# A change to a kernel

A Trainium2 kernel in Tile. Each change is traced through the code before it is run; then its result is given, and at the end why.

## The inputs

From the reference program:

~~~python
D_MODEL = 1024
BATCH = 1
SEQ = 512
DEPTH = 2
DEC_BATCH = 8
DEC_SEQ = 8
PAST_LEN = 4096
PAGE_SIZE = 128
D_RNN = D_MODEL
N_RNN_BLOCKS = 16
RNN_BLOCK = D_RNN // N_RNN_BLOCKS
CONV_A_WIDTH = 4
C_LRU = 8.0
D_SC = D_MODEL
CONV_B_WIDTH = 3
PROJ_COLS = D_RNN + 3 * D_SC + 2 * D_MODEL
N_KEYS = 128
N_EXPERTS = N_KEYS * N_KEYS
PEER_HEADS = 8
D_KEY = 256
D_KEY_HALF = D_KEY // 2
TOPK = 16
PEER_BLOCK = 128
EPS = 1e-6
kernel_name = "hybrid_rglru_shortconv_peer_step"
_drawn_inputs = setup_inputs
def setup_inputs(seed: int = 0) -> dict:
    key = jax.random.key(seed)
    ks = jax.random.split(key, 32)
    D = D_MODEL
    f32 = jnp.float32
    def nrm(k, shape, s):
        return jax.random.normal(k, shape, f32) * s
    a0 = jax.random.uniform(ks[18], (DEPTH, D_RNN), f32, 0.9, 0.999)
    a_base = a0 ** (1.0 / C_LRU)
    rg_lambda = jnp.log(a_base) - jnp.log1p(-a_base)
    return {
        'x_prompt': nrm(ks[0], (BATCH, SEQ, D), 1.0),
        'x_sample': nrm(ks[1], (DEC_BATCH, DEC_SEQ, D), 1.0),
        'c_prompt': nrm(ks[2], (BATCH, D), 1.0),
        'c_sample': nrm(ks[3], (DEC_BATCH, D), 1.0),
        'state_conv_a': nrm(ks[4], (DEPTH, DEC_BATCH, CONV_A_WIDTH - 1, D_RNN), 1.0),
        'state_h': nrm(ks[5], (DEPTH, DEC_BATCH, D_RNN), 0.5),
        'state_conv_b': nrm(ks[6], (DEPTH, DEC_BATCH, CONV_B_WIDTH - 1, D_SC), 1.0),
        'w_ada': nrm(ks[7], (DEPTH, D, 6 * D), 0.5 * D ** -0.5),
        'b_ada': nrm(ks[8], (DEPTH, 6 * D), 0.02),
        'norm1': 1.0 + nrm(ks[9], (DEPTH, D), 0.02),
        'norm2': 1.0 + nrm(ks[10], (DEPTH, D), 0.02),
        'w_in': nrm(ks[11], (DEPTH, D, PROJ_COLS), D ** -0.5),
        'conv_a_w': nrm(ks[12], (DEPTH, CONV_A_WIDTH, D_RNN), CONV_A_WIDTH ** -0.5),
        'conv_a_b': nrm(ks[13], (DEPTH, D_RNN), 0.02),
        'rg_w_a': nrm(ks[14], (DEPTH, N_RNN_BLOCKS, RNN_BLOCK, RNN_BLOCK), RNN_BLOCK ** -0.5),
        'rg_b_a': nrm(ks[15], (DEPTH, D_RNN), 0.02),
        'rg_w_x': nrm(ks[16], (DEPTH, N_RNN_BLOCKS, RNN_BLOCK, RNN_BLOCK), RNN_BLOCK ** -0.5),
        'rg_b_x': nrm(ks[17], (DEPTH, D_RNN), 0.02),
        'rg_lambda': rg_lambda,
        'conv_b_w': nrm(ks[19], (DEPTH, CONV_B_WIDTH, D_SC), CONV_B_WIDTH ** -0.5),
        'w_out': nrm(ks[20], (DEPTH, D, D), D ** -0.5),
        'peer_w_q': nrm(ks[21], (DEPTH, D, PEER_HEADS * D_KEY), D ** -0.5),
        'peer_sub_keys': nrm(ks[22], (DEPTH, PEER_HEADS, 2, N_KEYS, D_KEY_HALF), D_KEY_HALF ** -0.5),
        'peer_u': nrm(ks[23], (DEPTH, N_EXPERTS, D), D ** -0.5),
        'peer_v': nrm(ks[24], (DEPTH, N_EXPERTS, D), 0.5 * PEER_HEADS ** -0.5),
        'final_norm': 1.0 + nrm(ks[25], (D,), 0.02),
    }
def setup_inputs(seed=0):
    import zlib
    import numpy as np
    out = dict(_drawn_inputs(seed))
    spreads = {}
    factors = {'norm2': 5.873, 'rg_b_a': 8.0, 'rg_b_x': 6.534, 'final_norm': 2.788}
    for name, (base, spread) in spreads.items():
        noise = np.random.default_rng([zlib.crc32(name.encode()), seed]).standard_normal(out[name].shape)
        drawn = base * np.exp(spread * noise) if base else spread * noise
        out[name] = __import__('jax').numpy.asarray(drawn.astype(out[name].dtype))
    for name, factor in factors.items():
        out[name] = (out[name] * factor).astype(out[name].dtype)
    return out
~~~

## The kernel

This version passes the check below. Parts that the changes do not touch are left out, as marked.

~~~python
from contextlib import ExitStack
import numpy as np
import concourse.bass as bass
import concourse.tile as tile
from concourse import mybir
from concourse.masks import make_identity
from concourse._compat import with_exitstack
# ... lines 8 to 13 stand in the diff
ALU = mybir.AluOpType
AX = mybir.AxisListType
P = 128
L = 2
D = 1024
KT = D // P
NP = 512
SB, ST = 8, 8
NS = SB * ST
T = NP + NS
TH = T // 2
NSEQ = 1 + SB
NEXP = 16384
TD = 384
NT = TD // P
NG = (T - TD) // 64
NA = 96
GI = 8
# ... lines 32 to 37 stand in the diff
                rgwa, rgwx, bufa, h0, bufb, uT, utab, vtab, o_y, o_ca, o_h, o_cb):
    nc = tc.nc
    V, S, G, PE, SY = nc.vector, nc.scalar, nc.gpsimd, nc.tensor, nc.sync
    cp = ctx.enter_context(tc.tile_pool(name="cp", bufs=1))
    st = ctx.enter_context(tc.tile_pool(name="st", bufs=3))
    ps = ctx.enter_context(tc.tile_pool(name="ps", bufs=2, space=bass.MemoryType.PSUM))
    dr = ctx.enter_context(tc.tile_pool(name="dr", bufs=1, space=bass.MemoryType.DRAM))
    def big(name):
        return ps.tile([P, 2, 512], F32, tag="big", bufs=3, name=name)
    def small(name, shape=(P, 512)):
        return ps.tile(list(shape), F32, tag="small", bufs=2, name=name)
    x = cp.tile([P, KT, T], F32, name="x")
    cs = cp.tile([P, KT, NSEQ], F32, name="cs")
# ... lines 51 to 53 left out
    ident = cp.tile([P, P], F32, name="ident")
    make_identity(nc, ident)
    eye2 = cp.tile([P, 64], F32, name="eye2")
    V.tensor_tensor(out=eye2, in0=ident[:, 0:64], in1=ident[:, 64:128], op=ALU.add)
    ones = cp.tile([P, P], F32, name="ones")
    G.memset(ones, 1.0 / D)
    eps = cp.tile([P, 1], F32, name="eps")
    G.memset(eps, EPS)
    iota = cp.tile([P, P], F32, name="iota")
# ... lines 63 to 76 stand in the diff
        SY.dma_start(raw, src)
        return raw
    def mm_tokens(out, hi, lo, xh, xl):
        for k in range(KT):
            w = slice(k * P, (k + 1) * P)
            for (a, b) in ((hi, xh), (hi, xl), (lo, xh)):
                for q in range(2):
                    PE.matmul(out[:, q, 0:TH], a[:, w], b[:, k, q * TH:(q + 1) * TH],
                              start=(k == 0 and a is hi and b is xh), stop=(k == KT - 1 and a is lo))
    def view2(ap):
        return ap.rearrange("p (q t) -> p q t", q=2)
    def load_vecs(l):
# ... lines 89 to 107 stand in the diff
                            op=ALU.add)
        return mod
    def rstd_of(pool, nm):
        pv = big(f"pv{nm}")
        for k in range(KT):
            sq = pool.tile([P, T], F32, tag="sq", bufs=2, name=f"sq{nm}_{k}")
            S.activation(sq, x[:, k, :], AF.Square)
            for q in range(2):
                PE.matmul(pv[:, q, 0:TH], ones, sq[:, q * TH:(q + 1) * TH], start=(k == 0), stop=(k == KT - 1))
        sd = pool.tile([P, T], F32, tag="sd", bufs=1, name=f"sd{nm}")
        rs = pool.tile([P, T], F32, tag="rs", bufs=1, name=f"rs{nm}")
        for q in range(2):
# ... lines 120 to 126 stand in the diff
                               op0=ALU.add, op1=ALU.mult)
        B = mod[:, part * KT:(part + 1) * KT, :]
        rs = rstd_of(pool, nm)
        for k in range(KT):
            tmp = pool.tile([P, T], F32, tag="nt", bufs=2, name=f"nt{nm}_{k}")
            V.scalar_tensor_tensor(out=tmp[:, 0:NP], in0=x[:, k, 0:NP], scalar=A[:, k, 0:1], in1=rs[:, 0:NP],
                                   op0=ALU.mult, op1=ALU.mult)
            ts = pool.tile([P, NS], F32, tag="nts", bufs=2, name=f"nts{nm}_{k}")
            G.tensor_tensor(out=ts, in0=x[:, k, NP:T], in1=rs[:, NP:T], op=ALU.mult)
            t3 = ts.rearrange("p (b t) -> p b t", b=SB)
            G.tensor_tensor(out=t3, in0=t3, in1=A[:, k, 1:NSEQ].unsqueeze(2).to_broadcast([P, SB, ST]), op=ALU.mult)
# ... lines 138 to 147 stand in the diff
            mgl = mh.tile([P, KT, T], F32R, name="mgl")
            with tc.tile_pool(name=f"mx{l}", bufs=1) as mx:
                mixer_in(l, vt, mod, mx, mgh, mgl)
            g1 = mod[:, 2 * KT:3 * KT, :]
            for pr in range(KT // 2):
                raw = load_pair(wout[l, pr], f"wo{l}_{pr}")
                for u in range(2):
                    k = 2 * pr + u
                    hi, lo = split_blk(raw[:, u, :], f"wo{l}_{k}")
# ... lines 157 to 159 left out
    def residual(pool, nm, k, po, g):
        V.scalar_tensor_tensor(out=x[:, k, 0:TH], in0=po[:, 0, 0:TH], scalar=g[:, k, 0:1], in1=x[:, k, 0:TH],
                               op0=ALU.mult, op1=ALU.add)
        V.scalar_tensor_tensor(out=x[:, k, TH:NP], in0=po[:, 1, 0:NP - TH], scalar=g[:, k, 0:1],
                               in1=x[:, k, TH:NP], op0=ALU.mult, op1=ALU.add)
        tmp = pool.tile([P, NS], F32, tag="rsd", bufs=2, name=f"rsd{nm}")
        V.tensor_tensor(out=tmp.rearrange("p (b t) -> p b t", b=SB),
                        in0=po[:, 1, NP - TH:TH].rearrange("p (b t) -> p b t", b=SB),
                        in1=g[:, k, 1:NSEQ].unsqueeze(2).to_broadcast([P, SB, ST]), op=ALU.mult)
        V.tensor_tensor(out=x[:, k, NP:T], in0=x[:, k, NP:T], in1=tmp, op=ALU.add)
    def mixer_in(l, vt, mod, mx, mgh, mgl):
        hnh = mx.tile([P, KT, T], F32R, name="hnh")
        hnl = mx.tile([P, KT, T], F32R, name="hnl")
# ... lines 173 to 182 left out
        for t_, d_ in ((rga, rgwa), (rgx, rgwx)):
# ... lines 184 to 195 left out
        V.scalar_tensor_tensor(out=e, in0=lam, scalar=-1.0, in1=lam, op0=ALU.mult, op1=ALU.min)
        S.activation(e, e, AF.Exp)
        V.tensor_scalar(out=z, in0=e, scalar1=2.0, scalar2=None, op0=ALU.add)
        V.reciprocal(z, z)
        V.tensor_tensor(out=z, in0=z, in1=e, op=ALU.mult)
        V.tensor_tensor(out=z2, in0=z, in1=z, op=ALU.mult)
        V.memset(cc, 1.0 / 19.0)
        for n in (17, 15, 13, 11, 9, 7, 5, 3, 1):
            V.tensor_tensor(out=cc, in0=cc, in1=z2, op=ALU.mult)
            V.tensor_scalar(out=cc, in0=cc, scalar1=1.0 / n, scalar2=None, op0=ALU.add)
        V.tensor_tensor(out=cc, in0=cc, in1=z, op=ALU.mult)
        V.tensor_scalar(out=z, in0=lam, scalar1=-1.0, scalar2=0.0, op0=ALU.mult, op1=ALU.max)
# ... lines 208 to 214 stand in the diff
            blks = []
            for pr in range(3):
                raw = load_pair(win[l, 3 * c + pr], f"wi{l}_{c}_{pr}")
                blks += [raw[:, 0, :], raw[:, 1, :]]
            def proj(g):
                hi, lo = split_blk(blks[g], f"wi{l}_{c}_{g}")
# ... lines 221 to 226 stand in the diff
            xs = mx.tile([P, SB, ST + 3], F32, tag="xs", bufs=1, name=f"xs{l}_{c}")
            G.memset(xp[:, 0:3], 0.0)
            G.tensor_copy(xs[:, :, 0:3], ba[:, c])
            pa = proj(0)
            S.activation(xp[:, 3:3 + TH], pa[:, 0, 0:TH], AF.Copy)
            S.activation(xp[:, 3 + TH:3 + NP], pa[:, 1, 0:NP - TH], AF.Copy)
            S.activation(xs[:, :, 3:3 + ST], pa[:, 1, NP - TH:TH].rearrange("p (b t) -> p b t", b=SB), AF.Copy)
            G.tensor_copy(ca_o[:, c, 0, :], xp[:, NP:NP + 3])
# ... lines 235 to 251 left out
            for (o, w, b) in ((r, rga, O_RBA), (gi, rgx, O_RBX)):
                for q in range(2):
                    pg = small(f"pg{l}_{c}_{b}_{q}")
# ... lines 255 to 306 left out
            S.activation(mgh[:, c, :], yb, AF.Copy)
            V.tensor_tensor(out=mgl[:, c, :], in0=yb, in1=mgh[:, c, :].bitcast(F32), op=ALU.subtract)
        SY.dma_start(o_ca[l], ca_o)
        SY.dma_start(o_h[l], h_o)
        SY.dma_start(o_cb[l], cb_o)
    def peer(l, vt, mod):
        g2 = mod[:, 5 * KT:6 * KT, :]
# ... lines 314 to 326 stand in the diff
                    w = slice(k * P, (k + 1) * P)
                    for (a, b) in ((hi, h2h), (hi, h2l), (lo, h2h)):
# ... lines 329 to 394 stand in the diff
        V.max(out=sv[:, 0:8], in_=sc)
        V.max_index(out=si[:, 0:8], in_max=sv[:, 0:8], in_values=sc)
        s2 = pool.tile([P, P], F32, tag="s2", bufs=2, name=f"s2{nm}")
# ... lines 398 to 406 stand in the diff
                        in1=sv4[:, :, 1, :].unsqueeze(2).to_broadcast([P, nh, 16, 16]), op=ALU.add)
        fv = pool.tile([P, nh, 16], F32, tag="fv", bufs=2, name=f"fv{nm}")
        fi = pool.tile([P, nh, 16], U32, tag="fi", bufs=2, name=f"fi{nm}")
        for h in range(nh):
            V.max(out=fv[:, h, 0:8], in_=cand[:, h, :])
            V.max_index(out=fi[:, h, 0:8], in_max=fv[:, h, 0:8], in_values=cand[:, h, :])
            c2 = pool.tile([P, 256], F32, tag="c2", bufs=2, name=f"c2{nm}_{h}")
            V.match_replace(out=c2, in_to_replace=fv[:, h, 0:8], in_values=cand[:, h, :], imm_value=NEG)
            V.max(out=fv[:, h, 8:16], in_=c2)
            V.max_index(out=fi[:, h, 8:16], in_max=fv[:, h, 8:16], in_values=c2)
        ex = pool.tile([P, nh, 16], F32, tag="ex", bufs=1, name=f"ex{nm}")
        sm = pool.tile([P, nh], F32, tag="sm", bufs=1, name=f"sm{nm}")
        V.tensor_tensor(out=ex, in0=fv, in1=fv[:, :, 0:1].to_broadcast([P, nh, 16]), op=ALU.subtract)
# ... lines 420 to 429 stand in the diff
            if a == 0:
                V.tensor_scalar(out=pi, in0=fi, scalar1=4, scalar2=None, op0=ALU.logical_shift_right)
            else:
                V.tensor_scalar(out=pi, in0=fi, scalar1=15, scalar2=None, op0=ALU.bitwise_and)
            V.tensor_copy(pf, pi)
            eq = pool.tile([P, n, 16], BF16, tag="eq", bufs=1, name=f"eq{nm}_{a}")
# ... lines 436 to 518 stand in the diff
            raw = load_pair(uT[l, pr], f"u{l}_{pr}")
# ... lines 520 to 535 stand in the diff
    def phase_b(l, pb, g2, gd, ad, u_mm, pump):
        pv = [big(f"pvo{l}_{t}") for t in range(NT)]
        order = list(range(NA, P, GI)) + list(range(0, NA, GI))
        nblk = 0
        for i0 in order:
# ... lines 541 to 544 left out
            if i0 < NA:
                at = pb.tile([P, GI, TD], F32, tag="at", bufs=2, name=f"at{l}_{i0}")
                for n in range(GI // 2):
                    SY.dma_start(at[:, 2 * n:2 * n + 2, :], ad[i0 // 2 + n])
            for pr in range(GI // 2):
                vraw = load_pair(vtab[l * NEXP + (i0 + 2 * pr) * P:l * NEXP + (i0 + 2 * pr + 2) * P, :]
                                 .rearrange("(a j) d -> j a d", a=2), f"v{l}_{i0}_{pr}")
                uraw = load_pair(uT[l, i0 // 2 + pr], f"ub{l}_{i0}_{pr}") if at is None else None
# ... lines 553 to 565 stand in the diff
                    V.tensor_tensor(out=w.rearrange("p (n t) -> p n t", t=16),
                                    in0=act.rearrange("p (n t) -> p n t", t=16), in1=gt[:, :, i - i0, :], op=ALU.mult)
                    S.activation(wh, w, AF.Copy)
                    V.tensor_tensor(out=wl, in0=w, in1=wh.bitcast(F32), op=ALU.subtract)
                    for t in range(NT):
                        tk = slice(t * P, (t + 1) * P)
                        for (a, b) in ((wh, vh), (wh, vl), (wl, vh)):
                            for q in range(2):
                                PE.matmul(pv[t][:, q, :], a[:, tk], b[:, q * 512:(q + 1) * 512],
# ... lines 575 to 581 stand in the diff
            S.activation(yt.rearrange("p (q n) -> p q n", q=2), pv[t], AF.Copy)
            for q in range(2):
                pt = small(f"pyt{l}_{t}_{q}")
                for kk in range(4):
                    k = 4 * q + kk
                    PE.transpose(pt[:, kk * P:(kk + 1) * P], yt[:, k * P:(k + 1) * P], ident)
                for kk in range(4):
                    k = 4 * q + kk
# ... lines 590 to 598 stand in the diff
        rs = rstd_of(fp, "f")
        for k in range(KT):
            y = fp.tile([P, T], F32, tag="y", bufs=3, name=f"y{k}")
            V.scalar_tensor_tensor(out=y, in0=x[:, k, :], scalar=fn[:, k:k + 1], in1=rs, op0=ALU.mult, op1=ALU.mult)
            SY.dma_start(o_y[:, k, :], y)
# ... lines 604 to 607 left out
def _layout(i):
# ... lines 609 to 615 left out
    def pm(v, lead=()):
# ... lines 617 to 640 left out
def kernel(**inputs):
# ... lines 642 to 645 left out
    for name, a in _layout(inputs).items():
        arrays[f"in_{name}_dram"] = a
        args.append(nc.dram_tensor(f"in_{name}_dram", a.shape, mybir.dt.from_np(a.dtype), kind="ExternalInput").ap())
    for n, shape in enumerate(_OUTS):
        args.append(nc.dram_tensor(f"out_{n}_dram", shape, F32, kind="ExternalOutput").ap())
# ... lines 651 to 661 left out
~~~

## The check

Each version is built for the chip and then run in the instruction-level simulator with its race detector on. The run must end, and the outputs must be finite and agree with the reference within bounds. A version can fail by a data race, a semaphore race, a deadlock, NaN or inf, wrong values, a read of memory that it has not written, or a refusal by the build. The simulator fills memory that was never written with NaN and refuses most reads of bytes that still belong to an earlier tile. Tile gives a tile its slot at its first write; tiles of one tag take their slots in the order in which the code first writes them, while other ready work may be reordered; a deadlock over slots is found when the kernel is built.

## Change 1, to the kernel above

~~~diff
--- before.py
+++ after.py
@@ -8,6 +8,7 @@
 F32 = mybir.dt.float32
 F32R = mybir.dt.float32r
 BF16 = mybir.dt.bfloat16
+F16 = mybir.dt.float16
 I32 = mybir.dt.int32
 U32 = mybir.dt.uint32
 AF = mybir.ActivationFunctionType
@@ -32,6 +33,11 @@
 NCH = TD // 16
 EPS = 1e-6
 NEG = -3.0e38
+GS = 16384.0
+ROWS = 5
+SHARE_A, SHARE_B = 0.4, 0.3
+BP = (1, 1)
+QPUMP, APUMP, BPUMP = 16, 4, 3
 O_BADA, O_N1, O_N2, O_CAB, O_RBA, O_RBX, O_LAM, O_CAW, O_CBW, NV = 0, 48, 56, 64, 72, 80, 88, 96, 128, 152
 @with_exitstack
 def hybrid_step(ctx: ExitStack, tc: tile.TileContext, xT, cT, wada, vecs, fnorm, win, wout, wq, subk,
@@ -63,14 +69,24 @@
     G.iota(iota, pattern=[[1, P]], base=0, channel_multiplier=0, allow_small_or_imprecise_dtypes=True)
     io16 = cp.tile([P, 16], BF16, name="io16")
     V.tensor_copy(io16, iota[:, 0:16])
+    chl = cp.tile([P, KT, 2 * NSEQ], F32R, name="chl")
+    S.activation(chl[:, :, 0:NSEQ], cs, AF.Copy)
+    V.tensor_tensor(out=chl[:, :, NSEQ:2 * NSEQ], in0=cs, in1=chl[:, :, 0:NSEQ].bitcast(F32), op=ALU.subtract)
+    sel = cp.tile([2 * NSEQ, NSEQ], F32, name="sel")
+    V.tensor_tensor(out=sel, in0=ident[0:2 * NSEQ, 0:NSEQ], in1=ident[0:2 * NSEQ, NSEQ:2 * NSEQ], op=ALU.add)
     fn = cp.tile([P, KT], F32, name="fn")
     SY.dma_start(fn, fnorm)
-    lo_turn = [0]
-    def split_blk(raw, nm):
+    turn = [0.0]
+    def split_blk(raw, nm, pool_share=0.0):
         hi = st.tile([P, D], F32R, tag="hi", name=f"hi_{nm}")
         lo = st.tile([P, D], F32R, tag="lo", name=f"lo_{nm}")
         S.activation(hi, raw, AF.Copy)
-        V.tensor_tensor(out=lo, in0=raw, in1=hi.bitcast(F32), op=ALU.subtract)
+        turn[0] += pool_share
+        e = V
+        if turn[0] >= 1.0:
+            turn[0] -= 1.0
+            e = G
+        e.tensor_tensor(out=lo, in0=raw, in1=hi.bitcast(F32), op=ALU.subtract)
         return hi, lo
     def load_pair(src, nm):
         raw = st.tile([P, 2, D], F32, tag="raw", bufs=3, name=f"raw_{nm}")
@@ -89,19 +105,26 @@
         vt = cp.tile([P, NV], F32, tag="vecs", bufs=2, name=f"vecs{l}")
         SY.dma_start(vt, vecs[l])
         return vt
-    def ada(l, vt):
-        mod = cp.tile([P, 48, NSEQ], F32, tag="mod", bufs=2, name=f"mod{l}")
-        for ch in range(24):
+    mods = {}
+    def ada(l, vt, chunks):
+        if l not in mods:
+            mods[l] = cp.tile([P, 48, NSEQ], F32, tag="mod", bufs=2, name=f"mod{l}")
+        mod = mods[l]
+        for ch in chunks:
             raw = load_pair(wada[l, ch], f"ada{l}_{ch}")
-            wv = raw.rearrange("p a b -> p (a b)").rearrange("p (k n) -> p k n", k=KT)
+            hl = [split_blk(raw[:, u, :], f"ada{l}_{ch}_{u}", 0.34) for u in range(2)]
             pm = small(f"pm{l}_{ch}")
             for k in range(KT):
-                PE.matmul(pm[0:NSEQ, 0:256], cs[:, k, :], wv[:, k, :], start=(k == 0), stop=(k == KT - 1))
-            ms = cp.tile([NSEQ, 256], F32, tag="ms", bufs=2, name=f"ms{l}_{ch}")
-            S.activation(ms, pm[0:NSEQ, 0:256], AF.Copy)
+                hi, lo = hl[k // 4]
+                w = slice((k % 4) * 256, (k % 4 + 1) * 256)
+                for z in (hi, lo):
+                    PE.matmul(pm[0:2 * NSEQ, 0:256], chl[:, k, :], z[:, w], start=(k == 0 and z is hi),
+                              stop=(k == KT - 1 and z is lo))
+            ms = cp.tile([2 * NSEQ, 256], F32, tag="ms", bufs=2, name=f"ms{l}_{ch}")
+            S.activation(ms, pm[0:2 * NSEQ, 0:256], AF.Copy)
             pt = small(f"pt{l}_{ch}")
             for q in range(2):
-                PE.transpose(pt[:, q * 16:q * 16 + NSEQ], ms[:, q * P:(q + 1) * P], ident[0:NSEQ, 0:NSEQ])
+                PE.matmul(pt[:, q * 16:q * 16 + NSEQ], ms[:, q * P:(q + 1) * P], sel, start=True, stop=True)
             V.tensor_tensor(out=mod[:, 2 * ch:2 * ch + 2, :],
                             in0=pt[:, 0:32].rearrange("p (q s) -> p q s", q=2)[:, :, 0:NSEQ],
                             in1=vt[:, O_BADA + 2 * ch:O_BADA + 2 * ch + 2].unsqueeze(2).to_broadcast([P, 2, NSEQ]),
@@ -120,7 +143,7 @@
             S.activation(sd[:, q * TH:(q + 1) * TH], pv[:, q, 0:TH], AF.Sqrt, bias=eps[:, 0:1])
             V.reciprocal(rs[:, q * TH:(q + 1) * TH], sd[:, q * TH:(q + 1) * TH])
         return rs
-    def norm_mod(pool, mod, nrm, part, nm, xh, xl, keep=None):
+    def norm_mod(pool, mod, nrm, part, nm, put):
         A = pool.tile([P, KT, NSEQ], F32, tag="A", bufs=1, name=f"A{nm}")
         sc = mod[:, (part + 1) * KT:(part + 2) * KT, :]
         V.scalar_tensor_tensor(out=A, in0=sc, scalar=1.0, in1=nrm.unsqueeze(2).to_broadcast([P, KT, NSEQ]),
@@ -138,10 +161,7 @@
             G.tensor_tensor(out=tmp[:, NP:T].rearrange("p (b t) -> p b t", b=SB), in0=t3,
                             in1=B[:, k, 1:NSEQ].unsqueeze(2).to_broadcast([P, SB, ST]), op=ALU.add)
             S.activation(tmp[:, 0:NP], tmp[:, 0:NP], AF.Identity, bias=B[:, k, 0:1])
-            S.activation(xh[:, k, :], tmp, AF.Copy)
-            V.tensor_tensor(out=xl[:, k, :], in0=tmp, in1=xh[:, k, :].bitcast(F32), op=ALU.subtract)
-            if keep is not None:
-                G.tensor_copy(keep[:, k, :], tmp[:, TD:T])
+            put(k, tmp)
     def mixer(l, vt, mod):
         with tc.tile_pool(name=f"mh{l}", bufs=1) as mh:
             mgh = mh.tile([P, KT, T], F32R, name="mgh")
@@ -208,7 +228,10 @@
         V.scalar_tensor_tensor(out=cc, in0=cc, scalar=2.0, in1=z, op0=ALU.mult, op1=ALU.add)
         V.tensor_scalar(out=cn, in0=cc, scalar1=-8.0, scalar2=None, op0=ALU.mult)
         V.tensor_scalar(out=chf, in0=cc, scalar1=4.0, scalar2=None, op0=ALU.mult)
-        norm_mod(mx, mod, vt[:, O_N1:O_N1 + KT], 0, f"a{l}", hnh, hnl)
+        def put(k, tmp):
+            S.activation(hnh[:, k, :], tmp, AF.Copy)
+            V.tensor_tensor(out=hnl[:, k, :], in0=tmp, in1=hnh[:, k, :].bitcast(F32), op=ALU.subtract)
+        norm_mod(mx, mod, vt[:, O_N1:O_N1 + KT], 0, f"a{l}", put)
         def work(c, nm, bufs=1):
             return mx.tile([P, T], F32, tag=nm, bufs=bufs, name=f"{nm}{l}_{c}")
         for c in range(KT):
@@ -221,6 +244,9 @@
                 o = big(f"pj{l}_{c}_{g}")
                 mm_tokens(o, hi, lo, hnh, hnl)
                 return o
+            if l == 0:
+                ada(0, vt, range(8 + 2 * c, 10 + 2 * c))
+                ada(1, vts[1], range(3 * c, 3 * c + 3))
             def v(off, n=1):
                 return vt[:, off + c * n:off + (c + 1) * n]
             xp = mx.tile([P, NP + 3], F32, tag="xp", bufs=1, name=f"xp{l}_{c}")
@@ -314,13 +340,19 @@
         gd = [dr.tile([P, P, 16], F32, name=f"gd{l}_{n}") for n in range(NCH)]
         ad = [dr.tile([P, 2, TD], F32, name=f"ad{l}_{n}") for n in range(NA // 2)]
         with tc.tile_pool(name=f"pg{l}", bufs=1) as pg:
-            h2h = pg.tile([P, KT, T], F32R, name="h2h")
-            h2l = pg.tile([P, KT, T], F32R, name="h2l")
-            gidx = [pg.tile([P, 64], I32, name=f"gidx{g}") for g in range(NG)]
-            gate = [pg.tile([P, 64], F32, name=f"gate{g}") for g in range(NG)]
-            keep = pg.tile([P, KT, T - TD], F32, name="keep")
-            with tc.tile_pool(name=f"pn{l}", bufs=1) as pn:
-                norm_mod(pn, mod, vt[:, O_N2:O_N2 + KT], 3, f"b{l}", h2h, h2l, keep=keep)
+            h2h = pg.tile([P, KT, TD], F32R, name="h2h")
+            h2l = pg.tile([P, KT, TD], F32R, name="h2l")
+            gidx = pg.tile([P, NG, 4, 16], I32, name="gidx")
+            gate = pg.tile([P, NG, 4, 16], F32, name="gate")
+            dot = pg.tile([P, NG, 4, 16], F32, name="dot")
+            xt = {}
+            gtasks = []
+            gpos = [0]
+            def pump(n):
+                while n > 0 and gpos[0] < len(gtasks):
+                    gtasks[gpos[0]]()
+                    gpos[0] += 1
+                    n -= 1
             def u_mm(i, hi, lo):
                 pu = small(f"pu{l}_{i}")
                 for k in range(KT):
@@ -329,66 +361,58 @@
                         PE.matmul(pu[:, 0:TD], a[:, w], b[:, k, 0:TD],
                                   start=(k == 0 and a is hi and b is h2h), stop=(k == KT - 1 and a is lo))
                 return pu
-            def gather_tasks(g):
-                xt = pg.tile([P, D], F32, tag="xt", bufs=1, name=f"xt{l}_{g}")
-                dot = pg.tile([P, 64], F32, tag="dot", bufs=2, name=f"dot{l}_{g}")
-                acc = pg.tile([P, D], F32, tag="acc", bufs=1, name=f"acc{l}_{g}")
-                def rows():
-                    for q in range(2):
-                        pt = small(f"pxt{l}_{g}_{q}")
-                        for kk in range(4):
-                            k = 4 * q + kk
-                            dup = pg.tile([P, 2, 64], F32, tag="dup", bufs=2, name=f"dup{l}_{g}_{k}")
-                            G.tensor_copy(dup, keep[:, k, g * 64:(g + 1) * 64].unsqueeze(1).to_broadcast([P, 2, 64]))
-                            PE.transpose(pt[:, kk * P:(kk + 1) * P], dup.rearrange("p a b -> p (a b)"), ident)
-                        S.activation(xt[:, q * 512:(q + 1) * 512], pt, AF.Copy)
-                def udot(s):
-                    ur = pg.tile([P, D], F32, tag="rows", bufs=4, name=f"ur{l}_{g}_{s}")
-                    G.indirect_dma_start(out=ur, out_offset=None, in_=utab,
-                                         in_offset=bass.IndirectOffsetOnAxis(ap=gidx[g][:, s:s + 1], axis=0))
-                    V.tensor_tensor_reduce(out=ur, in0=ur, in1=xt, scale=1.0, scalar=0.0, op0=ALU.mult, op1=ALU.add,
-                                           accum_out=dot[:, s:s + 1])
-                def weigh():
-                    S.activation(dot, dot, AF.Gelu)
-                    V.tensor_tensor(out=dot, in0=dot, in1=gate[g], op=ALU.mult)
-                def vsum(s):
-                    vr = pg.tile([P, D], F32, tag="rows", bufs=4, name=f"vr{l}_{g}_{s}")
-                    G.indirect_dma_start(out=vr, out_offset=None, in_=vtab,
-                                         in_offset=bass.IndirectOffsetOnAxis(ap=gidx[g][:, s:s + 1], axis=0))
-                    if s == 0:
-                        V.tensor_scalar(out=acc, in0=vr, scalar1=dot[:, 0:1], scalar2=None, op0=ALU.mult)
-                    else:
-                        V.scalar_tensor_tensor(out=acc, in0=vr, scalar=dot[:, s:s + 1], in1=acc,
+            def rows_of(tab, nm, off):
+                rt = pg.tile([P, D], F32, tag="rows", bufs=ROWS, name=f"{nm}{l}_{off[0]}_{off[1]}_{off[2]}")
+                g, h, k = off
+                G.indirect_dma_start(out=rt, out_offset=None, in_=tab,
+                                     in_offset=bass.IndirectOffsetOnAxis(ap=gidx[:, g, h, k:k + 1], axis=0))
+                return rt
+            def udot(g, h, k):
+                ur = rows_of(utab, "ur", (g, h, k))
+                V.tensor_tensor_reduce(out=ur, in0=ur, in1=xt[g], scale=1.0, scalar=0.0, op0=ALU.mult, op1=ALU.add,
+                                       accum_out=dot[:, g, h, k:k + 1])
+            def weigh():
+                S.activation(dot, dot, AF.Gelu)
+                V.tensor_tensor(out=dot.rearrange("p g h k -> p (g h k)"), in0=dot.rearrange("p g h k -> p (g h k)"),
+                                in1=gate.rearrange("p g h k -> p (g h k)"), op=ALU.mult)
+            acc = {}
+            def vsum(g, h, k):
+                vr = rows_of(vtab, "vr", (g, h, k))
+                w = dot[:, g, h, k:k + 1]
+                if h == 0 and k == 0:
+                    acc[g] = pg.tile([P, D], F32, tag="xt", bufs=NG, name=f"acc{l}_{g}")
+                    V.tensor_scalar(out=acc[g], in0=vr, scalar1=w, scalar2=None, op0=ALU.mult)
+                else:
+                    V.scalar_tensor_tensor(out=acc[g], in0=vr, scalar=w, in1=acc[g], op0=ALU.mult, op1=ALU.add)
+            def finish(g):
+                pf = small(f"pf{l}_{g}")
+                for k in range(KT):
+                    PE.matmul(pf[:, k * 64:(k + 1) * 64], acc[g][:, k * P:(k + 1) * P], eye2, start=True, stop=True)
+                c0 = TD + g * 64
+                if c0 < NP:
+                    for k in range(KT):
+                        V.scalar_tensor_tensor(out=x[:, k, c0:c0 + 64], in0=pf[:, k * 64:(k + 1) * 64],
+                                               scalar=g2[:, k, 0:1], in1=x[:, k, c0:c0 + 64],
                                                op0=ALU.mult, op1=ALU.add)
-                def finish():
-                    pf = small(f"pf{l}_{g}")
-                    for k in range(KT):
-                        PE.matmul(pf[:, k * 64:(k + 1) * 64], acc[:, k * P:(k + 1) * P], eye2, start=True, stop=True)
-                    c0 = TD + g * 64
-                    if c0 < NP:
-                        for k in range(KT):
-                            V.scalar_tensor_tensor(out=x[:, k, c0:c0 + 64], in0=pf[:, k * 64:(k + 1) * 64],
-                                                   scalar=g2[:, k, 0:1], in1=x[:, k, c0:c0 + 64],
-                                                   op0=ALU.mult, op1=ALU.add)
-                    else:
-                        tmp = pg.tile([P, KT, SB, ST], F32, tag="fin", bufs=1, name=f"fin{l}_{g}")
-                        V.tensor_tensor(out=tmp, in0=pf.rearrange("p (k b t) -> p k b t", k=KT, b=SB),
-                                        in1=g2[:, :, 1:NSEQ].unsqueeze(3).to_broadcast([P, KT, SB, ST]), op=ALU.mult)
-                        V.tensor_tensor(out=x[:, :, NP:T], in0=x[:, :, NP:T],
-                                        in1=tmp.rearrange("p k b t -> p k (b t)"), op=ALU.add)
-                return ([rows] + [lambda s=s: udot(s) for s in range(64)] + [weigh]
-                        + [lambda s=s: vsum(s) for s in range(64)] + [finish])
-            gtasks = []
-            for g in range(NG):
-                gtasks += gather_tasks(g)
-            gpos = [0]
-            def pump(n):
-                while n > 0 and gpos[0] < len(gtasks):
-                    gtasks[gpos[0]]()
-                    gpos[0] += 1
-                    n -= 1
+                else:
+                    tmp = pg.tile([P, KT, SB, ST], F32, tag="fin", bufs=1, name=f"fin{l}_{g}")
+                    V.tensor_tensor(out=tmp, in0=pf.rearrange("p (k b t) -> p k b t", k=KT, b=SB),
+                                    in1=g2[:, :, 1:NSEQ].unsqueeze(3).to_broadcast([P, KT, SB, ST]), op=ALU.mult)
+                    V.tensor_tensor(out=x[:, :, NP:T], in0=x[:, :, NP:T],
+                                    in1=tmp.rearrange("p k b t -> p k (b t)"), op=ALU.add)
+            def after_u():
+                gtasks.append(weigh)
+                for g in range(NG):
+                    gtasks.extend([lambda g=g, h=h, k=k: vsum(g, h, k) for h in range(4) for k in range(16)])
+                    gtasks.append(lambda g=g: finish(g))
             with tc.tile_pool(name=f"pa{l}", bufs=1) as pa:
-                phase_a(l, pa, h2h, h2l, gidx, gate, gd, ad, u_mm, pump)
+                svd = [pa.tile([P, 16, 16], F32, name=f"svd{t}") for t in range(NT)]
+                sid = [pa.tile([P, 16, 16], U32, name=f"sid{t}") for t in range(NT)]
+                with tc.tile_pool(name=f"pq{l}", bufs=1) as pq:
+                    queries(l, vt, mod, pg, pq, h2h, h2l, svd, sid, gidx, gate, xt, udot, gtasks, pump)
+                after_u()
+                with tc.tile_pool(name=f"pr{l}", bufs=1) as pr:
+                    phase_a(l, pr, svd, sid, gd, ad, u_mm, pump)
             with tc.tile_pool(name=f"pb{l}", bufs=1) as pb:
                 phase_b(l, pb, g2, gd, ad, u_mm, pump)
     def topk_half(pool, sv, si, sc, nm):
@@ -398,9 +422,8 @@
         V.match_replace(out=s2, in_to_replace=sv[:, 0:8], in_values=sc, imm_value=NEG)
         V.max(out=sv[:, 8:16], in_=s2)
         V.max_index(out=si[:, 8:16], in_max=sv[:, 8:16], in_values=s2)
-    def combine(pool, sv, si, nh, nm, gate, ii, jj):
+    def combine(pool, sv4, si4, nh, nm, gate, ii, jj, gscale=None):
         n = nh * 16
-        sv4 = sv.rearrange("p (h a) k -> p h a k", a=2)
         cand = pool.tile([P, nh, 256], F32, tag="cand", bufs=1, name=f"cand{nm}")
         V.tensor_tensor(out=cand.rearrange("p h (a b) -> p h a b", a=16),
                         in0=sv4[:, :, 0, :].unsqueeze(3).to_broadcast([P, nh, 16, 16]),
@@ -420,10 +443,11 @@
         S.activation(ex, ex, AF.Exp)
         V.tensor_reduce(out=sm, in_=ex, axis=AX.X, op=ALU.add)
         V.reciprocal(sm, sm)
+        if gscale is not None:
+            V.tensor_scalar(out=sm, in0=sm, scalar1=gscale, scalar2=None, op0=ALU.mult)
         V.tensor_tensor(out=gate, in0=ex, in1=sm.unsqueeze(2).to_broadcast([P, nh, 16]), op=ALU.mult)
-        sif = pool.tile([P, 2 * nh, 16], BF16, tag="sif", bufs=1, name=f"sif{nm}")
-        V.tensor_copy(sif, si)
-        sif4 = sif.rearrange("p (h a) k -> p h a k", a=2)
+        sif = pool.tile([P, nh, 2, 16], BF16, tag="sif", bufs=1, name=f"sif{nm}")
+        V.tensor_copy(sif, si4)
         for a, dst in ((0, ii), (1, jj)):
             pi = pool.tile([P, nh, 16], U32, tag="pi", bufs=1, name=f"pi{nm}_{a}")
             pf = pool.tile([P, nh, 16], BF16, tag="pf", bufs=1, name=f"pf{nm}_{a}")
@@ -436,83 +460,117 @@
             V.tensor_tensor(out=eq, in0=pf.rearrange("p h k -> p (h k)").unsqueeze(2).to_broadcast([P, n, 16]),
                             in1=io16.unsqueeze(1).to_broadcast([P, n, 16]), op=ALU.is_equal)
             eq4 = eq.rearrange("p (h k) b -> p h k b", h=nh)
-            V.tensor_tensor(out=eq4, in0=eq4, in1=sif4[:, :, a, :].unsqueeze(2).to_broadcast([P, nh, 16, 16]),
+            V.tensor_tensor(out=eq4, in0=eq4, in1=sif[:, :, a, :].unsqueeze(2).to_broadcast([P, nh, 16, 16]),
                             op=ALU.mult)
             V.tensor_reduce(out=dst, in_=eq, axis=AX.X, op=ALU.add)
-    def phase_a(l, pa, h2h, h2l, gidx, gate, gd, ad, u_mm, pump):
-        svd = [pa.tile([P, 16, 16], F32, name=f"svd{t}") for t in range(NT)]
-        sid = [pa.tile([P, 16, 16], U32, name=f"sid{t}") for t in range(NT)]
-        svg = [pa.tile([P, 8, 16], F32, name=f"svg{g}") for g in range(NG)]
-        sig = [pa.tile([P, 8, 16], U32, name=f"sig{g}") for g in range(NG)]
-        with tc.tile_pool(name=f"pq{l}", bufs=1) as pq:
-            sk = pq.tile([P, 16, P], F32, name="sk")
-            SY.dma_start(sk, subk[l])
-            for m in range(8):
-                raw = load_pair(wq[l, m], f"wq{l}_{m}")
-                pd = big(f"pd{l}_{m}")
-                pgs = small(f"pgs{l}_{m}")
-                for u in range(2):
-                    hp = m + 8 * u
-                    hi, lo = split_blk(raw[:, u, :], f"wq{l}_{hp}")
-                    pqs = big(f"pq{l}_{hp}")
-                    mm_tokens(pqs, hi, lo, h2h, h2l)
-                    qt = pq.tile([P, T], F32, tag="qt", bufs=2, name=f"qt{l}_{hp}")
-                    S.activation(view2(qt), pqs[:, :, 0:TH], AF.Copy)
-                    for t in range(NT):
-                        PE.matmul(pd[:, u, t * P:(t + 1) * P], qt[:, t * P:(t + 1) * P], sk[:, hp, :], start=True, stop=True)
-                    for g in range(NG):
-                        PE.matmul(pgs[u * 64:(u + 1) * 64, g * P:(g + 1) * P], qt[:, TD + g * 64:TD + (g + 1) * 64],
-                                  sk[:, hp, :], start=True, stop=True)
-                sd = pq.tile([P, 2, TD], F32, tag="sd", bufs=1, name=f"sd{l}_{m}")
-                sg = pq.tile([P, NG * P], F32, tag="sg", bufs=1, name=f"sg{l}_{m}")
-                S.activation(sg, pgs[:, 0:NG * P], AF.Copy)
-                S.activation(sd, pd[:, :, 0:TD], AF.Copy)
+    def queries(l, vt, mod, pg, pq, h2h, h2l, svd, sid, gidx, gate, xt, udot, gtasks, pump):
+        qbh = pq.tile([P, KT, TH], F32R, name="qbh")
+        qbl = pq.tile([P, KT, TH], F32R, name="qbl")
+        keep = pq.tile([P, KT, T - TD], F32, name="keep")
+        svg = pq.tile([P, NG, 8, 16], F32, name="svg")
+        sig = pq.tile([P, NG, 8, 16], U32, name="sig")
+        sk = pq.tile([P, 16, P], F32, name="sk")
+        SY.dma_start(sk, subk[l])
+        def put(k, tmp):
+            S.activation(h2h[:, k, :], tmp[:, 0:TD], AF.Copy)
+            V.tensor_tensor(out=h2l[:, k, :], in0=tmp[:, 0:TD], in1=h2h[:, k, :].bitcast(F32), op=ALU.subtract)
+            S.activation(qbh[:, k, :], tmp[:, TH:T], AF.Copy)
+            V.tensor_tensor(out=qbl[:, k, :], in0=tmp[:, TH:T], in1=qbh[:, k, :].bitcast(F32), op=ALU.subtract)
+            G.tensor_copy(keep[:, k, :], tmp[:, TD:T])
+        with tc.tile_pool(name=f"pn{l}", bufs=1) as pn:
+            norm_mod(pn, mod, vt[:, O_N2:O_N2 + KT], 3, f"b{l}", put)
+        def token_rows():
+            for g in range(NG):
+                xt[g] = pg.tile([P, D], F32, tag="xt", bufs=NG, name=f"xt{l}_{g}")
+                for q in range(2):
+                    pt = small(f"pxt{l}_{g}_{q}")
+                    for kk in range(4):
+                        k = 4 * q + kk
+                        dup = pq.tile([P, 2, 64], F32, tag="dup", bufs=2, name=f"dup{l}_{g}_{k}")
+                        G.tensor_copy(dup, keep[:, k, g * 64:(g + 1) * 64].unsqueeze(1).to_broadcast([P, 2, 64]))
+                        PE.transpose(pt[:, kk * P:(kk + 1) * P], dup.rearrange("p a b -> p (a b)"), ident)
+                    S.activation(xt[g][:, q * 512:(q + 1) * 512], pt, AF.Copy)
+        for m in range(8):
+            raw = load_pair(wq[l, m], f"wq{l}_{m}")
+            pd = big(f"pd{l}_{m}")
+            pgs = small(f"pgs{l}_{m}")
+            for u in range(2):
+                hp = m + 8 * u
+                hi, lo = split_blk(raw[:, u, :], f"wq{l}_{hp}", 0.5)
+                pqs = big(f"pq{l}_{hp}")
+                for k in range(KT):
+                    w = slice(k * P, (k + 1) * P)
+                    for (a, b0, b1) in ((hi, h2h, qbh), (hi, h2l, qbl), (lo, h2h, qbh)):
+                        f = dict(start=(k == 0 and a is hi and b0 is h2h), stop=(k == KT - 1 and a is lo))
+                        PE.matmul(pqs[:, 0, 0:TH], a[:, w], b0[:, k, 0:TH], **f)
+                        PE.matmul(pqs[:, 1, 0:TH], a[:, w], b1[:, k, :], **f)
+                qt = pq.tile([P, T], F32, tag="qt", bufs=2, name=f"qt{l}_{hp}")
+                S.activation(view2(qt), pqs[:, :, 0:TH], AF.Copy)
                 for g in range(NG):
-                    topk_half(pq, svg[g][:, m, :], sig[g][:, m, :], sg[:, g * P:(g + 1) * P], f"g{l}_{m}_{g}")
-                for u in range(2):
-                    for t in range(NT):
-                        topk_half(pq, svd[t][:, m + 8 * u, :], sid[t][:, m + 8 * u, :], sd[:, u, t * P:(t + 1) * P],
-                                  f"d{l}_{m}_{u}_{t}")
-        with tc.tile_pool(name=f"pr{l}", bufs=1) as pr_:
-            phase_a2(l, pr_, svd, sid, svg, sig, h2h, h2l, gidx, gate, gd, ad, u_mm, pump)
-    def phase_a2(l, pa, svd, sid, svg, sig, h2h, h2l, gidx, gate, gd, ad, u_mm, pump):
-        tasks = []
-        def group_combine(g):
-            ii = pa.tile([P, 64], F32, tag="ii", bufs=1, name=f"iig{l}_{g}")
-            jj = pa.tile([P, 64], F32, tag="jj", bufs=1, name=f"jjg{l}_{g}")
-            combine(pa, svg[g], sig[g], 4, f"g{l}_{g}", gate[g].rearrange("p (h k) -> p h k", h=4), ii, jj)
-            V.scalar_tensor_tensor(out=jj, in0=ii, scalar=float(P), in1=jj, op0=ALU.mult, op1=ALU.add)
-            V.tensor_scalar(out=gidx[g], in0=jj, scalar1=float(l * NEXP), scalar2=None, op0=ALU.add)
+                    PE.matmul(pgs[u * 64:(u + 1) * 64, g * P:(g + 1) * P], qt[:, TD + g * 64:TD + (g + 1) * 64],
+                              sk[:, hp, :], start=True, stop=True)
+                for t in range(NT):
+                    PE.matmul(pd[:, u, t * P:(t + 1) * P], qt[:, t * P:(t + 1) * P], sk[:, hp, :], start=True, stop=True)
+            sd = pq.tile([P, 2, TD], F32, tag="sd", bufs=2, name=f"sd{l}_{m}")
+            sg = pq.tile([P, NG * P], F32, tag="sg", bufs=2, name=f"sg{l}_{m}")
+            S.activation(sg, pgs[:, 0:NG * P], AF.Copy)
+            S.activation(sd, pd[:, :, 0:TD], AF.Copy)
+            for g in range(NG):
+                topk_half(pq, svg[:, g, m, :], sig[:, g, m, :], sg[:, g * P:(g + 1) * P], f"g{l}_{m}_{g}")
+            if m == 0:
+                token_rows()
+            if m % 2:
+                h = m // 2
+                ii = pq.tile([P, NG, 16], F32, tag="ii", bufs=1, name=f"iig{l}_{h}")
+                jj = pq.tile([P, NG, 16], F32, tag="jj", bufs=1, name=f"jjg{l}_{h}")
+                combine(pq, svg[:, :, m - 1:m + 1, :], sig[:, :, m - 1:m + 1, :], NG, f"g{l}_{h}", gate[:, :, h, :], ii, jj)
+                V.scalar_tensor_tensor(out=jj, in0=ii, scalar=float(P), in1=jj, op0=ALU.mult, op1=ALU.add)
+                V.tensor_scalar(out=gidx[:, :, h, :], in0=jj, scalar1=float(l * NEXP), scalar2=None, op0=ALU.add)
+                gtasks.extend([lambda g=g, h=h, k=k: udot(g, h, k) for g in range(NG) for k in range(16)])
+                pump(QPUMP)
+            for u in range(2):
+                for t in range(NT):
+                    topk_half(pq, svd[t][:, m + 8 * u, :], sid[t][:, m + 8 * u, :], sd[:, u, t * P:(t + 1) * P],
+                              f"d{l}_{m}_{u}_{t}")
+    def phase_a(l, pa, svd, sid, gd, ad, u_mm, pump):
         ijg = {}
         def dense_combine(t):
             ii = pa.tile([P, P], F32, tag="ii", bufs=1, name=f"iid{l}_{t}")
             jj = pa.tile([P, P], F32, tag="jj", bufs=1, name=f"jjd{l}_{t}")
             gg = pa.tile([P, P], F32, tag="gg", bufs=1, name=f"ggd{l}_{t}")
-            combine(pa, svd[t], sid[t], 8, f"d{l}_{t}", gg.rearrange("p (h k) -> p h k", h=8), ii, jj)
+            gh = pa.tile([P, P], F16, tag="gh", bufs=1, name=f"ghd{l}_{t}")
+            gl = pa.tile([P, P], F32, tag="gl", bufs=1, name=f"gld{l}_{t}")
+            combine(pa, svd[t].rearrange("p (h a) k -> p h a k", a=2), sid[t].rearrange("p (h a) k -> p h a k", a=2),
+                    8, f"d{l}_{t}", gg.rearrange("p (h k) -> p h k", h=8), ii, jj, gscale=GS)
+            V.tensor_copy(gh, gg)
+            V.tensor_tensor(out=gl, in0=gg, in1=gh, op=ALU.subtract)
             pt = small(f"ptd{l}_{t}")
-            for n, s_ in enumerate((ii, jj, gg)):
+            for n, s_ in enumerate((ii, jj, gg, gl)):
                 PE.transpose(pt[:, n * P:(n + 1) * P], s_, ident)
-            ijg[t] = pa.tile([P, 3, P], F32, tag="ijg", bufs=2, name=f"ijg{l}_{t}")
-            S.activation(ijg[t].rearrange("p a b -> p (a b)"), pt[:, 0:3 * P], AF.Copy)
+            ijg[t] = pa.tile([P, 4, P], F32, tag="ijg", bufs=2, name=f"ijg{l}_{t}")
+            S.activation(ijg[t].rearrange("p a b -> p (a b)"), pt, AF.Copy)
         def gate_piece(t, ch):
             stg = pa.tile([P, P, 16], F32, tag="stg", bufs=2, name=f"stg{l}_{t}_{ch}")
             for half in range(2):
                 pgm = big(f"pgm{l}_{t}_{ch}_{half}")
                 for n in range(8):
                     c = ch * 16 + half * 8 + n
-                    B = pa.tile([P, P], F32, tag="B", bufs=4, name=f"B{l}_{t}_{c}")
-                    A = pa.tile([P, P], F32, tag="A", bufs=4, name=f"A{l}_{t}_{c}")
-                    V.tensor_scalar(out=B, in0=iota, scalar1=ijg[t][:, 1, c:c + 1], scalar2=None, op0=ALU.is_equal)
-                    V.tensor_scalar(out=A, in0=iota, scalar1=ijg[t][:, 0, c:c + 1], scalar2=ijg[t][:, 2, c:c + 1],
-                                    op0=ALU.is_equal, op1=ALU.mult)
-                    PE.matmul(pgm[:, n // 4, (n % 4) * P:(n % 4 + 1) * P], B, A, start=True, stop=True)
+                    B = pa.tile([P, P], F16, tag="B", bufs=6, name=f"B{l}_{t}_{c}")
+                    A = pa.tile([P, 2, P], F16, tag="A", bufs=6, name=f"A{l}_{t}_{c}")
+                    (G if c % BP[1] < BP[0] else V).tensor_scalar(
+                        out=B, in0=iota, scalar1=ijg[t][:, 1, c:c + 1], scalar2=None, op0=ALU.is_equal)
+                    o = pgm[:, n // 4, (n % 4) * P:(n % 4 + 1) * P]
+                    for z in range(2):
+                        V.tensor_scalar(out=A[:, z, :], in0=iota, scalar1=ijg[t][:, 0, c:c + 1],
+                                        scalar2=ijg[t][:, 2 + z, c:c + 1], op0=ALU.is_equal, op1=ALU.mult)
+                        PE.matmul(o, B, A[:, z, :], start=(z == 0), stop=(z == 1))
                 S.activation(stg[:, :, half * 8:half * 8 + 8].rearrange("p i t -> p t i"),
-                             pgm.rearrange("p q (t i) -> p (q t) i", i=P), AF.Copy)
+                             pgm.rearrange("p q (t i) -> p (q t) i", i=P), AF.Copy, scale=1.0 / GS)
             SY.dma_start(gd[t * 8 + ch], stg)
-        tasks += [(25.0, lambda g=g: group_combine(g)) for g in range(NG)]
+        tasks = []
         for t in range(NT):
-            tasks.append((45.0, lambda t=t: dense_combine(t)))
-            tasks += [(6.0, lambda t=t, ch=ch: gate_piece(t, ch)) for ch in range(8)]
+            tasks.append((34.0, lambda t=t: dense_combine(t)))
+            tasks += [(9.0, lambda t=t, ch=ch: gate_piece(t, ch)) for ch in range(8)]
         total = sum(c for c, _ in tasks)
         ti, done = 0, 0.0
         for pr in range(NA // 2):
@@ -520,16 +578,15 @@
             ao = pa.tile([P, 2, TD], F32, tag="ao", bufs=2, name=f"ao{l}_{pr}")
             for u in range(2):
                 i = 2 * pr + u
-                hi, lo = split_blk(raw[:, u, :], f"u{l}_{i}")
+                hi, lo = split_blk(raw[:, u, :], f"u{l}_{i}", SHARE_A)
                 pu = u_mm(i, hi, lo)
                 S.activation(ao[:, u, :], pu[:, 0:TD], AF.Gelu)
             SY.dma_start(ad[pr], ao)
-            while ti < len(tasks) and done <= total * (pr + 1) / (NA // 2 * 0.9):
+            while ti < len(tasks) and done <= total * (pr + 1) / (NA // 2 * 0.92):
                 done += tasks[ti][0]
                 tasks[ti][1]()
                 ti += 1
-            if ti >= NG:
-                pump(2)
+            pump(APUMP)
         while ti < len(tasks):
             tasks[ti][1]()
             ti += 1
@@ -553,13 +610,13 @@
                 for u in range(2):
                     i = i0 + 2 * pr + u
                     if at is None:
-                        hi, lo = split_blk(uraw[:, u, :], f"ub{l}_{i}")
+                        hi, lo = split_blk(uraw[:, u, :], f"ub{l}_{i}", SHARE_B)
                         pu = u_mm(i, hi, lo)
                         act = pb.tile([P, TD], F32, tag="act", bufs=2, name=f"act{l}_{i}")
                         S.activation(act, pu[:, 0:TD], AF.Gelu)
                     else:
                         act = at[:, i - i0, :]
-                    vh, vl = split_blk(vraw[:, u, :], f"v{l}_{i}")
+                    vh, vl = split_blk(vraw[:, u, :], f"v{l}_{i}", SHARE_B)
                     w = pb.tile([P, TD], F32, tag="w", bufs=2, name=f"w{l}_{i}")
                     wh = pb.tile([P, TD], F32R, tag="wh", bufs=2, name=f"wh{l}_{i}")
                     wl = pb.tile([P, TD], F32R, tag="wl", bufs=2, name=f"wl{l}_{i}")
@@ -575,7 +632,7 @@
                                           start=(nblk == 0 and a is wh and b is vh),
                                           stop=(nblk == P - 1 and a is wl))
                     nblk += 1
-                    pump(3)
+                    pump(BPUMP)
         pump(1 << 20)
         for t in range(NT):
             yt = pb.tile([P, D], F32, tag="at", bufs=2, name=f"yt{l}_{t}")
@@ -590,9 +647,10 @@
                     V.scalar_tensor_tensor(out=x[:, k, t * P:(t + 1) * P], in0=pt[:, kk * P:(kk + 1) * P],
                                            scalar=g2[:, k, 0:1], in1=x[:, k, t * P:(t + 1) * P],
                                            op0=ALU.mult, op1=ALU.add)
+    vts = [load_vecs(l) for l in range(L)]
     for l in range(L):
-        vt = load_vecs(l)
-        mod = ada(l, vt)
+        vt = vts[l]
+        mod = ada(l, vt, range(8)) if l == 0 else mods[l]
         mixer(l, vt, mod)
         peer(l, vt, mod)
     with tc.tile_pool(name="fp", bufs=1) as fp:
~~~

### Trace

1. Hunks in order.
- Adds F16 and the constants GS, ROWS, SHARE_A/B, BP and QPUMP/APUMP/BPUMP.
- Adds `chl` [128,8,18] F32R and `sel` [18,9] in cp. `split_blk` may now put the `lo` subtract on GpSimd (st tags hi, lo).
- `ada` takes a chunk list, splits its weights through hi/lo, and sums rows with `sel` (tags raw, hi, lo, small, ms, mod).
- `norm_mod` calls `put`, and the mixer has its own `put`.
- In the mixer's `c` loop, layer 0 calls `ada` between `def proj` and the first `proj` call.
- `peer` shrinks h2h/h2l to TD, merges gidx/gate/dot, and shares tag xt between xt and acc.
- `combine` takes 4-D views and a gate scale.
- `phase_a` splits into `queries` and `phase_a`. `gate_piece` uses fp16 with two matmuls per token.
- Pump rates change, and the top loop loads both `vts` first.

2. `ada` arithmetic. `raw` holds [128,2,1024], which flattens to k blocks of 256. For k=0, `hl[0]` columns 0:256; for k=3, `hl[0]` columns 768:1024; for k=7, `hl[1]` columns 768:1024. This matches the removed `wv` view. `pm[0:18, 0:256]` starts once at (k=0, hi) and stops at (k=7, lo). `sel` adds row s to row s+9, so `pt` is ms.T @ sel, [128,9]. The two `pt` groups (columns 0:9 and 16:25) each finish in one matmul, so the second clear of written-bits loses nothing. The values agree.

3. `chl` and `sel` are written at setup from `cs` and `ident`, before `ada` reads them. Does the GpSimd `lo` touch PSUM? Its operands `raw`, `hi` and `lo` are all st tiles in SBUF, so the PSUM prohibition stated in the Trainium skill's "GPSIMD Engine Reference" does not apply.

4. Which parts of `mod` exist before their readers? `range(8)` writes parts 0 to 15, and `norm_mod(..., 0, ...)` reads 0:8 and 8:16. In the loop, c=0 writes chunks 8,9, c=3 chunks 14,15 and c=7 chunks 22,23, so parts 16 to 47 are done after c=7. `g1` (16:24) is read after `mixer_in`. Layer 1 receives chunks 0..23 (3 per c), and `mods[1]` is full. Coverage is complete.

5. Slots at the inserted call. The `raw` tag has three: `raw = st.tile([P, 2, D], F32, tag="raw", bufs=3`. At l=0, c=0 the loop
`for pr in range(3): raw = load_pair(win[l, 3 * c + pr], ...)`
writes three tiles, R0, R1 and R2, kept in `blks`. Their readers are the `split_blk(blks[g])` calls inside `proj`, and `proj` is only defined at this point. The next statements are
`if l == 0: ada(0, vt, range(8 + 2 * c, 10 + 2 * c))`,
and the first printed call, `pa = proj(0)`, stands below them.

6. Can `ada`'s load take a slot? Its first `load_pair(wada[0, 8])` writes tile R3 of tag `raw`. Three slots hold R0, R1 and R2, so R3 needs R0 released. R0 is released after all its accessors: the splits of blks[0] and blks[1], in proj(0) and proj(1). Both come later in the code than R3.

7. Could the scheduler simply run proj(0)'s split before R3's load? Other ready work may be reordered, so the question turns on what that split writes. It writes `hi`, tag "hi" of st. `ada` calls `split_blk(raw[:, u, :], ...)` twice per chunk, on the same tags hi and lo, and those writes come earlier in the code. Tiles of one tag are first written in code order, so proj(0)'s hi cannot take a slot until `ada`'s hi tiles have been written.

`ada`'s first hi is `S.activation(hi, raw, AF.Copy)` reading R3. The cycle is: R3's DMA waits for R0's release; R0's release waits for proj(0)'s split; proj(0)'s hi waits behind `ada`'s hi; `ada`'s hi waits for R3. The `small` tag does not break it, and no earlier reader of R0 exists in the printed lines. Five chunks per trip (two plus three) all sit ahead of `proj(0)`, so the very first trip closes the cycle whatever the timing. The build finds this as a deadlock over slots.

8. Does the passing code have the same shape? There the fourth load in tag order is the next trip's first, after every `proj` whose call is printed or belongs to the same c. In the initial `ada(0, vt, range(8))` each raw is consumed before the next load in code, so that one runs freely.

9. The query path. `qbh` holds tokens 288:576 and `h2h` holds 0:384; the q=0 matmul reads 0:288 and q=1 reads all 288 columns of `qbh`. Both fit. `pd` and two `pqs` take three big tiles, six banks; small takes two. For m=1, `svg[:, :, 0:2, :]` gives head 0 on partitions 0 to 63 and head 4 on the rest, as before.

10. Group `combine` passes `ii` as [128,3,16] to `V.tensor_reduce(out=dst, in_=eq, ...)`, where eq is [128,48,16]. The element counts agree, 48 against 48, but the ranks differ. Whether the builder insists on equal shape is not printed, and the Trainium skill does not say. This stays a possible refusal.

11. Tag xt with bufs=3: xt[0..2] are read by 192 `udot` tasks, all queued before `weigh`, and acc[0..2] are first written after it. Four pumps of 16 and 48 of 4 give 256 tasks, taken in that order; with the readers of xt ahead of the first writes of acc, there is no cycle here.

12. `gate_piece`: each gate times 16384 stays under fp16's largest 65504, and the residue `gl` goes through the second matmul. The z=0 and z=1 matmuls of a token are adjacent on TensorE. A z=0 of token c+1 slipping ahead would clear the bank's bits, as the skill's page "PSUM — Partial Sum Buffer" describes. Both write one bank of the tile `pgm`, and Tile gives two TensorE instructions on one bank of a tile queue order, so a slip is not indicated. The evacuation scales by 1/16384.

13. Weighing. The slot cycle of steps 5 to 7 is certain on every schedule that obeys the tag order and is met when the build schedules layer 0's first mixer trip. The rank mismatch in step 10 is only possible. The forecast is a deadlock at build: `ada`'s raw load stuck behind `blks`.

Verdict before the run: it deadlocks (chance of passing: 8 in 100).

### Result

The version was refused by the build.

~~~text
ValueError: Not enough space for pool "pn0" with 14.28125 kb per partition, max_allocated=0 in MemoryType.SB. There was 7.46875 kb per partition left
  Pool allocated at kernel.py:480
  line 710, in kernel: hybrid_step(tc, *args)
~~~

## Trying a fix

The message asks 14.28125 kb per partition for "pn0" and reports 7.46875 kb left: 6.8125 kb short. `norm_mod` and `rstd_of` account for pn0: `sq` and `nt` 4608 bytes each, `sd` and `rs` 2304 each, `nts` 512, `A` 288; 14624 in all. The change opens pn inside pq, which also reserves the head loop's tiles, among them `qt`, doubled `sd` and `sg`, `cand`, `c2` and `eq`, about 24 KB used only after pn closes. A repair must let those tiles share pn's space; opening their pool after pn keeps ROWS and every buffer count. Steps 5 to 7 found a separate slot cycle, which this message neither shows nor disproves: putting the `ada` calls ahead of the three loads into `blks` breaks it.

~~~diff
--- before.py
+++ after.py
@@ -236,4 +236,7 @@
             return mx.tile([P, T], F32, tag=nm, bufs=bufs, name=f"{nm}{l}_{c}")
         for c in range(KT):
+            if l == 0:
+                ada(0, vt, range(8 + 2 * c, 10 + 2 * c))
+                ada(1, vts[1], range(3 * c, 3 * c + 3))
             blks = []
             for pr in range(3):
@@ -245,7 +248,4 @@
                 mm_tokens(o, hi, lo, hnh, hnl)
                 return o
-            if l == 0:
-                ada(0, vt, range(8 + 2 * c, 10 + 2 * c))
-                ada(1, vts[1], range(3 * c, 3 * c + 3))
             def v(off, n=1):
                 return vt[:, off + c * n:off + (c + 1) * n]
@@ -480,4 +480,7 @@
         with tc.tile_pool(name=f"pn{l}", bufs=1) as pn:
             norm_mod(pn, mod, vt[:, O_N2:O_N2 + KT], 3, f"b{l}", put)
+        with tc.tile_pool(name=f"pw{l}", bufs=1) as pw:
+            query_heads(l, pg, pw, h2h, h2l, qbh, qbl, keep, svg, sig, sk, svd, sid, gidx, gate, xt, udot, gtasks, pump)
+    def query_heads(l, pg, pq, h2h, h2l, qbh, qbl, keep, svg, sig, sk, svd, sid, gidx, gate, xt, udot, gtasks, pump):
         def token_rows():
             for g in range(NG):
~~~

The outer pq keeps about 35 KB and pw takes about 24 KB after pn has closed, so the later peak equals the former pq alone, which fitted with 7.46875 kb left; the pn peak is lower. With `ada` ahead of `blks`, each of its raw tiles is split before the next waits, and all chunks still come before `g1` is read. Remaining risks are the differing ranks of step 10, which the build did not name, and a fault behind the space refusal. Chance of passing: 77 in 100.

The patched version passed the check.

The pass confirms that the pools fit and that no slot deadlock remains. The patch cures the space fault; the patched version was not run on a chip. The moved `ada` calls were not run apart, so neither the cycle nor the need for that hunk is proven. Sharing those bytes is not the only repair, as the text before the run has it: four `rows` slots with single `sd` and `sg` would free 8704 bytes, more than the 6976 that were short. With the patch, `pw` tiles placed on bytes of `pn` wait for the last use of the `pn` tiles there. `sk` could move to `pw` too.

## Why change 1 failed

The rule is that pools open together each need their own bytes in a partition, while a pool opened after another has closed may take the same bytes. The limit on their sum is the usable size per partition, about 208 KiB by the Trainium skill's page "SBUF — State Buffer". Before the change `pn` closed inside `pg` before `pa` and `pq` were opened.

On a chip. The build refuses this version, so no program exists and nothing reaches a chip.

The trace in hindsight. No step added up SBUF. Step 1 says only that `phase_a` "splits into `queries` and `phase_a`" and does not list that `pn` now nests inside `pa` and `pq`. Step 9 says "Both fit", but of column ranges, and counts only PSUM banks. The trace took it for granted that the pools fit, although three `acc`/`xt` slots, five `rows` slots, `qbh`, `qbl`, and doubled `sd` and `sg` stood in the diff. Nearly all shapes are printed.

Step 13 ranked the slot cycle of steps 5 to 7 first and called it certain. It may well be a real second fault, since by the stated order of one tag it closes in the printed code. No run shows the deadlock: the failing version was refused over space, and the patched version had already moved the `ada` calls. Step 10's rank mismatch is closed for this check, since the patched version passed with the group `combine` call and its reduce unchanged.

To carry over. When a change moves a scoped pool inside others that are still open, or enlarges those pools, add up the bytes per partition of every pool open at that line against the usable SBUF, before judging order and slots.
